# A change to a kernel

A Trainium2 kernel in raw Bass. Each change is traced through the code before it is run; then its result is given, and at the end why.

## The inputs

From the reference program:

~~~python
D_MODEL = 1024
BATCH = 1
SEQ = 512
DEPTH = 1
CHUNK = 64
HEAD_DIM = 64
CONV_GROUPS = 8
CONV_DIM = CONV_GROUPS * HEAD_DIM
RWKV_HEADS = 8
RWKV_DIM = RWKV_HEADS * HEAD_DIM
MIX_DIM = CONV_DIM + RWKV_DIM
CONV_K = 3
DECAY_RANK = 64
ICLR_RANK = 64
GATE_RANK = 160
D_FF = 2816
RWKV_COLS = 3 * RWKV_DIM + DECAY_RANK + ICLR_RANK + GATE_RANK
IN_COLS = 3 * CONV_DIM + RWKV_COLS
RMS_EPS = 1e-6
GN_EPS = HEAD_DIM * 1e-5
DEPTH_2 = 2
Q_BLOCK = 128
EPS = 1e-6
GLA_HEADS = 4
GLA_DK = 64
GLA_DV = 128
GLA_RANK = 16
GLA_TAU = 16.0
DSA_HEADS = 4
DSA_HD = 128
IDX_HEADS = 8
IDX_HD = 64
TOPK_MAX = 256
DIFF_HEADS = 4
DIFF_HD = 64
BR_W = 512
N_BRANCH = 3
N_IN = int(sum(SIZES))
SPLIT_AT = [int(s) for s in np.cumsum(SIZES)[:-1]]
F32 = jnp.float32
_drawn_inputs = setup_inputs
def setup_inputs(seed=0):
    out = dict(first_inputs(seed))
    for name, value in second_inputs(seed + 1).items():
        if name != "x":
            out[name + "_2"] = value
    return out
def setup_inputs(seed=0):
    import zlib
    import numpy as np
    out = dict(_drawn_inputs(seed))
    spreads = {}
    factors = {'w2': 2.688,
     'a0': 2.822,
     'k_k': 5.236,
     'k_a': 4.63,
     'lnx_w': 5.042,
     'lnx_b': 7.663,
     'post_mix_g': 2.888,
     'pre_ffn_g': 2.881,
     'ffn_conv_b': 4.502,
     'post_ffn_g': 4.039,
     'norm_g_2': 3.809,
     'gla_ba_2': 3.949,
     'gla_norm_g_2': 8.0,
     'dsa_qn_g_2': 8.0,
     'dsa_kn_g_2': 8.0,
     'diff_qn_g_2': 8.0,
     'diff_kn_g_2': 8.0,
     'diff_lq1_2': 4.373,
     'diff_lk1_2': 8.0,
     'diff_lq2_2': 3.369,
     'diff_lk2_2': 8.0}
    for name, (base, spread) in spreads.items():
        noise = np.random.default_rng([zlib.crc32(name.encode()), seed]).standard_normal(out[name].shape)
        drawn = base * np.exp(spread * noise) if base else spread * noise
        out[name] = __import__('jax').numpy.asarray(drawn.astype(out[name].dtype))
    for name, factor in factors.items():
        out[name] = (out[name] * factor).astype(out[name].dtype)
    return out
~~~

## The kernel

This version passes the check below. Parts that the changes do not touch are left out, as marked.

~~~python
import concourse.bass as bass
from concourse import mybir
F32 = mybir.dt.float32
F32R = mybir.dt.float32r
ALU = mybir.AluOpType
ACT = mybir.ActivationFunctionType
AX_X = mybir.AxisListType.X
P = 128
T = 512
D = 1024
TT = T // P
KT = D // P
# ... lines 13 to 16 left out
BR = 512
JT = BR // P
GN_EPS = 64 * 1e-5
DECAY = 0.6065306597126334
RS = 32
# ... lines 22 to 28 left out
    at, out = 0, {}
# ... lines 30 to 33 left out
ROW, ROWS = numbered((("pre_mix", 8), ("mu_r", 4), ("mu_k", 4), ("mu_v", 4), ("mu_wa", 1), ("mu_g", 2), ("w0", 4),
# ... lines 35 to 52 left out
        self.moved = {}
class Engine:
# ... lines 55 to 58 left out
    def key(self, step):
        return step if self.stage is None or step[0] in SHARED else (self.stage, step)
    def counted(self, step):
        self.n += 1
        step = self.key(step)
        assert step not in self.steps.found, step
        self.steps.found[step] = (self.name, self.n)
    def alias(self, step, same):
        self.steps.found[self.key(step)] = self.steps.found[self.key(same)]
    def moved(self, step, name, dmas):
        self.steps.moved[name] = self.steps.moved.get(name, 0) + 16 * dmas
        step = self.key(step)
        assert step not in self.steps.found, step
        self.steps.found[step] = (name, self.steps.moved[name])
    def at(self, step):
        known = self.steps.known
        return known.found[self.key(step)][1] if known else 0
# ... lines 76 to 81 left out
    def so_far(self):
        return self.n if self.steps.known else 0
    def wait_ge(self, sem, value):
        if self.covered.get(sem.name, 0) < value:
            self.covered[sem.name] = value
            self.eng.wait_ge(sem, value)
def lay_out(nc, A):
    m = Map()
    def place(name, shape, dt, at):
        return nc.alloc_sbuf_tensor_at(name, shape, dt, offset=at)
    def area(start):
        at = [start]
        def take(name, shape, dt=F32):
            n = 4
            for s in shape[1:]:
                n *= s
            t = place(name, shape, dt, at[0])
            at[0] += (n + 31) // 32 * 32
            assert at[0] <= nc.sbuf_usable_end // 32 * 32, (name, at[0])
            return t
        return take, at
    take, at = area(BASE)
# ... lines 104 to 113 left out
    m.ident = take("ident", [P, P])
# ... lines 115 to 126 left out
    take, at = area(m.arena)
# ... lines 128 to 138 left out
    m.Vt_at = at[0]
    m.Vt = take("v_tokens", [P, TT, BR])
    m.bv_at = at[0]
    m.bv = take("bonus_v", [P, JT, T])
    m.yT_at = at[0]
    m.yT = take("y_feats", [P, JT, T])
    m.ya_at = at[0]
# ... lines 146 to 152 stand in the diff
    shared = at[0]
    m.smask_w = place("score_masks_wide", [P, 2, P], F32, m.Vt_at)
    m.lmask_w = place("level_masks_wide", [P, LEVELS, P], F32, m.Vt_at + 8 * P)
    m.xn1 = place("x_normed", [P, TT, D], F32, m.APR_at)
    m.vq = place("v_feats", [P, JT, T], F32, m.yT_at)
    take, at = area(shared)
# ... lines 159 to 163 left out
    m.w1L = place("w_32_lo", [P, KT, 32], F32R, at[0])
# ... lines 165 to 169 left out
    for j, start in ((1, m.cu_at), (2, m.ya_at), (3, m.bv_at)):
        m.Ep.append(place(f"decay_pos{j}", [P, 2 * TT, CK + 1], F32, start))
        m.Em.append(place(f"decay_neg{j}", [P, 2 * TT, CK + 1], F32, start + 8 * TT * (CK + 1)))
    m.rn_at = at[0]
    m.rn = take("norm_rows", [P, T])
    m.gate = take("gates", [P, JT, T])
    m.rn2 = take("y_norm_rows", [P, P])
    m.yrH = take("y_rows_hi", [P, P], F32R)
    m.yrL = place("y_rows_lo", [P, P], F32R, m.prow_at)
# ... lines 179 to 185 stand in the diff
    m.wad = take("decay_iclr_lr", [P, T])
    m.gB = take("conv_gate", [P, 2, T])
    assert at[0] <= m.low_at + 4 * TT * D
    take, at = area(shared)
# ... lines 190 to 193 left out
    m.X = [take("inverse0", [P, 2 * JT, 2, CK]), place("inverse1", [P, 2 * JT, 2, CK], F32, bt_at)]
# ... lines 195 to 200 left out
    take, at = area(m.low_at)
# ... lines 202 to 214 left out
    take, at = area(m.APR_at)
# ... lines 216 to 226 left out
    take, at = area(m.arena)
# ... lines 228 to 233 left out
    take, at = area(m.arena)
# ... lines 235 to 242 left out
def constants(pool, m):
    q = pool.eng
    def step(ins, name):
        ins.then_inc(pool.done, 1)
# ... lines 247 to 293 left out
def split_hi(act, m, g, n):
# ... lines 295 to 298 left out
    act.eng.activation(m.wh[:, g % 2, 0:n], m.raw[:, g % 2, 0:n], ACT.Copy).then_inc(act.done, 1)
    act.counted(("w hi", g))
def split_hi_halves(act, m, g, n):
# ... lines 302 to 304 left out
    for half in range(2):
        c = slice(n // 2 * half, n // 2 * (half + 1))
        act.wait_ge(act.done, act.so_far())
        act.eng.activation(m.wh[:, g % 2, c], m.raw[:, g % 2, c], ACT.Copy).then_inc(act.done, 1)
        act.counted(("w hi", g) if half else ("w hi half", g))
def split_hi_half(act, m, g, n, half):
# ... lines 311 to 314 left out
    act.eng.activation(m.wh[:, g % 2, c], m.raw[:, g % 2, c], ACT.Copy).then_inc(act.done, 1)
    act.counted(("w hi", g) if half else ("w hi half", g))
def split_lo_halves(dve, m, g, n):
    for half in range(2):
# ... lines 319 to 321 left out
        dve.eng.tensor_tensor(m.wl[:, g % 2, c], m.raw[:, g % 2, c], m.wh[:, g % 2, c].bitcast(F32),
                              ALU.subtract).then_inc(dve.done, 1)
# ... lines 324 to 352 left out
    def key(self, step, *t):
        return ("seam", self.name, step) + t
# ... lines 355 to 376 left out
def seam_hi(act, m, seam, t):
    for q in range(2):
        act.wait_ge(act.done, act.so_far())
        act.wait_ge(act.sems["pe"], act.at(seam.key("turn", t, q)))
        act.eng.activation(m.hH[:, 4 * q:4 * q + 4, P * t:P * t + P],
                           m.PS[:, seam.bank(t, q), :].rearrange("p (a b) -> p a b", a=4), ACT.Copy).then_inc(act.done, 1)
        act.counted(seam.key("hi", t, q))
def seam_lo(dve, m, seam, t):
    for q in range(2):
# ... lines 386 to 388 left out
        dve.eng.tensor_tensor(m.hL[:, h[0], h[1]], m.PS[:, seam.bank(t, q), :].rearrange("p (a b) -> p a b", a=4),
                              m.hH[:, h[0], h[1]].bitcast(F32), ALU.subtract).then_inc(dve.done, 1)
        dve.counted(seam.key("lo", t, q))
def post_add(dve, m, seam, t):
# ... lines 393 to 397 left out
    dve.wait_ge(*dve.point(seam.key("post loaded")))
# ... lines 399 to 409 left out
def pre_norm(dve, m, seam, t):
# ... lines 411 to 415 left out
    dve.wait_ge(*dve.point(seam.key("pre loaded")))
    if t >= 2:
        dve.wait_ge(dve.sems["pe"], dve.at(seam.key("turn", t - 2, 1)))
# ... lines 419 to 426 left out
def split_rows(dve, m, rows, step):
    dve.wait_ge(dve.done, dve.so_far())
    dve.eng.tensor_copy(m.rnH[:, :], rows).then_inc(dve.done, 1)
    dve.counted((step, "hi"))
    dve.wait_ge(dve.done, dve.so_far())
    dve.eng.tensor_tensor(m.rnL[:, :], rows, m.rnH[:, :].bitcast(F32), ALU.subtract).then_inc(dve.done, 1)
# ... lines 433 to 436 left out
        last = pe.eng.matmul(out[q, :], m.ind[:, kind, q], x[:, j, :], start=begin, stop=end, skip_group_check=True)
# ... lines 438 to 460 left out
class Banks:
    def __init__(self, pe):
        self.pe, self.reader = pe, {}
    def use(self, bank, reader):
        if bank in self.reader:
            owner, value = self.reader[bank]
            self.pe.wait_ge(self.pe.sems[owner], value)
        known = self.pe.steps.known
        self.reader[bank] = known.found[self.pe.key(reader)] if known else ("pe", 0)
def turn(pe, m, banks, step, bank, reader, blocks, rows=P, at=0):
    banks.use(bank, reader)
    m.bank[pe.key(step)] = bank
    for i, b in enumerate(blocks):
        n = b.shape[1]
        last = pe.eng.transpose(m.PS[0:n, bank, rows * i:rows * i + rows], b, m.ident[at:at + rows, at:at + rows])
    last.then_inc(pe.done, 1)
    pe.counted(step)
# ... lines 478 to 483 left out
def mixer(m, A, done, sems, seam):
    pe_done, act_done, dve_done, pool_done = (done[n] for n in ("pe", "act", "dve", "pool"))
    PS = m.PS
# ... lines 487 to 500 left out
    params_loaded, frows_loaded, lr_loaded, g2_loaded, gain_loaded = (
        sems(n) for n in ("params_loaded", "frows_loaded", "lr_loaded", "g2_loaded", "gain_loaded"))
    def view(buf, p):
# ... lines 504 to 510 stand in the diff
    def bank(p, i):
        return i if p >= CONV else 2 * (p % 2) + i
    def tok(s):
        return slice(CK * s, CK * s + CK)
    def col(name, j=0, rows=P):
        return m.pcol[0:rows, ROW[name] + j:ROW[name] + j + 1]
    rowsrc = [(ROW["pre_mix"], A["pre_mix_g"].rearrange("l (a b) -> (l a) b", b=P)),
              (ROW["mu_r"], A["shift_mu"][:, 0:3 * BR + P].rearrange("l (a b) -> (l a) b", b=P)),
              (ROW["mu_g"], A["shift_mu"][:, 3 * BR + P:3 * BR + 2 * P]),
              (ROW["mu_g"] + 1, A["shift_mu"][:, 3 * BR + 2 * P:3 * BR + 2 * P + 32])]
    rowsrc += [(ROW[n], A[n].rearrange("l (a b) -> (l a) b", b=P)) for n in ("w0", "a0", "k_k", "k_a", "lnx_w", "lnx_b")]
# ... lines 522 to 528 left out
    def sync(E):
        sp = E.eng
        for t in range(TT):
            sp.dma_start(m.x1[:, t, :], A["x"][0, P * t:P * t + P, :]).then_inc(x_loaded[t], 16)
            E.moved(("x first", t), f"x_loaded{t}", 1)
        for p in range(NP):
            src, c, w = panels[p]
            s = src.rearrange("(k q) n -> q k n", q=P)
            if p == 1:
                sp.dma_start(m.w1[:, :, :], s[:, :, c:c + w]).then_inc(w1_loaded, 16)
# ... lines 539 to 543 left out
            if p < NPROJ:
                for k in (0, 4):
                    sp.dma_start(view(m.raw, p)[:, k:k + 4, :], s[:, k:k + 4, c:c + w]).then_inc(w_loaded[g % 2], 16)
            else:
                k0, c = JT * ((p - NPROJ) // 2), T * ((p - NPROJ) % 2)
                for k in (0, 2):
                    sp.dma_start(view(m.raw, p)[:, k:k + 2, :], s[:, k0 + k:k0 + k + 2, c:c + T]).then_inc(
                        w_loaded[g % 2], 16)
            E.moved(("w raw", g), f"w_loaded{g % 2}", 2)
            if p == NP - 1:
                E.wait_ge(pe_done, E.at(("score 23 mm", TT - 1)))
                E.wait_ge(pe_done, E.at(("score 1 mm", TT - 1)))
                E.wait_ge(pe_done, E.at(("turn bk", TT - 1, 1)))
# ... lines 557 to 565 left out
                for t in range(TT):
                    sp.dma_start(m.x[:, t, :], A["x"][0, P * t:P * t + P, :]).then_inc(x_loaded[t], 16)
                    E.moved(("x again", t), f"x_loaded{t}", 1)
                sp.dma_start(seam.post[:, :], A["post_mix_g"].partition_broadcast(P)).then_inc(gain_loaded, 16)
                sp.dma_start(seam.pre[:, :], A["pre_ffn_g"].partition_broadcast(P)).then_inc(gain_loaded, 16)
# ... lines 571 to 574 left out
    def tensor(E, banks):
# ... lines 576 to 582 left out
        def turned(step, reader, blocks, rows=P):
# ... lines 584 to 591 left out
        def panel(p, only=None):
            E.wait_ge(*E.point(("w lo", p)))
            H, L = view(m.wh, p), view(m.wl, p)
            for i in range((panels[p][2] + P - 1) // P):
# ... lines 596 to 598 left out
                b, c = 2 * (p % 2) + i, slice(P * i, P * i + n)
                banks.use(b, ("evac", p, i))
                project(E, m, (lambda k: H[:, k, c], lambda k: L[:, k, c]),
                        (lambda k: m.hH[:, k, :], lambda k: m.hL[:, k, :]), PS[0:n, b, :]).then_inc(pe_done, 1)
# ... lines 603 to 615 stand in the diff
        E.wait_ge(pool_done, E.at("constants"))
        turn(E, m, banks, "turn ind", 3, ("ind", 1), [m.ind[:, i, :] for i in range(4)])
        for j in range(4):
            banks.use(4 + j, ("n1", "lo", j))
        for t in range(TT):
            if t == TT - 2:
                E.wait_ge(*E.point("rows loaded"))
                turn(E, m, banks, "turn params", 2, "params", [m.prow[:, :]])
            E.wait_ge(*E.point(("n1", "xn a", t)))
            for j in range(4):
                last = pe.transpose(PS[:, 4 + j, P * t:P * t + P], m.xn1[:, t, P * j:P * j + P], m.ident[:, :])
# ... lines 627 to 667 left out
        E.wait_ge(*E.point("frows loaded"))
# ... lines 669 to 672 left out
        E.wait_ge(*E.point("lr loaded"))
# ... lines 674 to 678 left out
        panel(3, only=1)
        panel(4, only=0)
# ... lines 681 to 684 left out
        panel(4, only=1)
        panel(5, only=0)
# ... lines 687 to 690 left out
            b = m.bank[E.key(("rn spread", j))] = aux_bank(("kkn", j))
            spread.append((("rn spread", j), j, PS[:, b, :]))
# ... lines 693 to 700 stand in the diff
        for j in range(JT):
            E.wait_ge(dve_done, E.at(("rkr", j)))
            one(("bonus", j), ("bonus v", j), m.bd[:, :], m.sq[:, j, :])
        panel(CONV, only=1)
        def turn_v(c):
            E.wait_ge(dve_done, E.at(("q", NZ - 1)))
            turn(E, m, banks, ("turn v", c), (1, 1, 4, 5)[c], ("v tokens", c), [m.vq[:, j, P * c:P * c + P] for j in range(JT)])
        def y_mean(t, b):
            E.wait_ge(dve_done, E.at(("y", 2 * t + 1)))
            banks.use(b, ("y centred", t))
# ... lines 711 to 719 left out
        def y_spread(t, b):
            E.wait_ge(dve_done, E.at(("y rstd", t)))
            E.wait_ge(act_done, E.at(("spread rows", JT - 1)))
# ... lines 723 to 730 left out
        def fill(slot):
# ... lines 732 to 735 left out
            for p, i, k in steps:
# ... lines 737 to 740 left out
                H, L = view(m.wh, p), view(m.wl, p)
# ... lines 742 to 752 left out
        def out_part(q, t, ks):
            p, tt, k0 = NPROJ + q, slice(P * t, P * t + P), JT * (q // 2)
            H, L = view(m.wh, p), view(m.wl, p)
# ... lines 756 to 925 left out
        for before in [("prep", j) for j in range(JT)]:
# ... lines 927 to 999 left out
    def scalar(E):
# ... lines 1001 to 1035 left out
        act.activation(m.wh[:, FIRST, 0:half], m.raw[:, FIRST, 0:half], ACT.Copy).then_inc(act_done, 1)
        E.counted(("w hi half", FIRST))
        E.wait_ge(dve_done, E.at("params"))
        for j in range(KT):
            E.wait_ge(act_done, E.so_far())
            E.wait_ge(pe_done, E.at(("n1", "turn", j)))
            act.activation(m.hH[:, j, :], PS[:, 4 + j % 4, :], ACT.Copy, scale=col("pre_mix", j)).then_inc(act_done, 1)
# ... lines 1043 to 1045 left out
        act.activation(m.w1H[:, :, :], m.w1[:, :, :], ACT.Copy).then_inc(act_done, 1)
        E.counted("w1 hi")
        for i in range(2):
            E.wait_ge(act_done, E.so_far())
            E.wait_ge(pe_done, E.at("turn ind"))
            act.activation(m.indT[:, 2 * i:2 * i + 2, :].rearrange("p a b -> p (a b)"),
                           PS[:, m.bank[E.key("turn ind")], 2 * P * i:2 * P * i + 2 * P], ACT.Copy,
                           scale=(4 / RS, 2 / RS)[i]).then_inc(act_done, 1)
            E.counted(("ind", i))
        E.wait_ge(act_done, E.so_far())
        E.wait_ge(dve_done, E.at(("n1", "xn", 3)))
        act.dma_start(m.w2a2[0:64, :], A["w2"][0]).then_inc(lr_loaded, 16)
# ... lines 1058 to 1065 stand in the diff
        z = 0
        def shifted(n):
            nonlocal z
            for z in range(z, z + n):
                p, i, rows, mu, _ = ztiles[z]
# ... lines 1071 to 1075 left out
                act.activation(m.zs[0:rows, z % 2, 1:T + 1], PS[0:rows, bank(p, i), :], ACT.Copy,
                               scale=m.pcol[0:rows, mu:mu + 1]).then_inc(act_done, 1)
# ... lines 1078 to 1087 left out
        def sigmoids(j):
# ... lines 1089 to 1095 left out
            act.activation(m.BK[:, 0, j, :], PS[:, m.bank[E.key(("za", j))], :], ACT.Sigmoid,
# ... lines 1097 to 1100 left out
        E.wait_ge(act_done, E.so_far())
        E.wait_ge(dve_done, E.at(("q", 2)))
        act.activation(m.wad[0:64, :], m.wad[0:64, :], ACT.Tanh).then_inc(act_done, 1)
# ... lines 1104 to 1111 stand in the diff
        sigmoids(1)
        split(4)
        shifted(1)
# ... lines 1115 to 1135 left out
        def gates(j0):
            for j in (j0, j0 + 1):
                E.wait_ge(act_done, E.so_far())
                E.wait_ge(pe_done, E.at(("gate", j)))
                act.activation(m.gate[:, j, :], PS[:, m.bank[E.key(("gate", j))], :], ACT.Copy).then_inc(act_done, 1)
                E.counted(("gate out", j))
# ... lines 1142 to 1147 left out
        def evacuate(p, i):
            E.wait_ge(act_done, E.so_far())
            E.wait_ge(pe_done, E.at(("panel", p, i)))
            act.activation(m.gB[:, i, :], PS[:, bank(p, i), :], ACT.Copy).then_inc(act_done, 1)
# ... lines 1152 to 1156 left out
        def v_tokens(c):
            E.wait_ge(act_done, E.so_far())
            E.wait_ge(pe_done, E.at(("turn v", c)))
            act.activation(m.Vt[:, c, :], PS[:, m.bank[E.key(("turn v", c))], :], ACT.Copy).then_inc(act_done, 1)
# ... lines 1161 to 1171 left out
        def mix_hi(kind, part, t0, t1):
# ... lines 1173 to 1176 left out
            act.activation(m.hH[:, JT * kind:JT * kind + JT, tt], src[:, :, tt], ACT.Copy).then_inc(act_done, 1)
# ... lines 1178 to 1191 left out
        def spread_rows():
# ... lines 1193 to 1198 left out
            for j in range(JT):
                q = slice(RS * j, RS * j + RS)
                act.activation(m.spreadY[q, j, :], m.indT[q, HALF_Q, :].bitcast(F32), ACT.Copy).then_inc(act_done, 1)
                E.counted(("spread rows", j))
        def gate_scaled(j):
            E.wait_ge(act_done, E.so_far())
            E.wait_ge(dve_done, E.at(("bonus gated", j)))
            act.activation(m.gate[:, j, :], m.gate[:, j, :], ACT.Copy, scale=col("lnx_w", j)).then_inc(act_done, 1)
            E.counted(("gate scaled", j))
        def odd_ident(u):
            E.wait_ge(act_done, E.so_far())
            x = m.id64[:, 1:CK:2]
            act.activation(m.X[u][:, :, :, 1:CK:2].rearrange("p a e n -> p (a e) n"),
                           bass.AP(tensor=x.tensor, offset=x.offset, ap=[x.ap[0], [0, 4 * JT], x.ap[1]]),
                           ACT.Copy).then_inc(act_done, 1)
            E.counted(("X odd", u))
        def bk_tokens(c, q):
            E.wait_ge(act_done, E.so_far())
            E.wait_ge(pe_done, E.at(("turn bk", c, q)))
            dst = m.KT if q else m.BT[c % 2]
            act.activation(dst[:, :, :].rearrange("p j n -> p (j n)"), PS[:, m.bank[E.key(("turn bk", c, q))], :],
                           ACT.Copy).then_inc(act_done, 1)
            E.counted(("bk tokens", c, q))
        def inverse_t(c, l):
            E.wait_ge(act_done, E.so_far())
            E.wait_ge(pe_done, E.at(("XT mm", c, l)))
            act.activation(m.XT[c][:, :, :].rearrange("p h n -> p (h n)"), PS[:, m.bank[E.key(("XT mm", c, l))], :],
                           ACT.Copy).then_inc(act_done, 1)
            E.counted(("XT", c, l))
        def state_sa(s):
# ... lines 1229 to 1231 left out
            act.activation(m.sa[tok(d), :].rearrange("p (a n) -> p a n", a=2), PS[tok(d), TB:TB + 2, 0:256],
                           ACT.Copy).then_inc(act_done, 1)
            E.counted(("sa", s))
        def y_state(s):
            for e in range(2):
                E.wait_ge(act_done, E.so_far())
                E.wait_ge(pe_done, E.at(("y state mm", s)))
                act.activation(m.yT[tok(e), :, tok(s)],
                               PS[tok(1 - e), KR + 1 - s % 2, 256:512].rearrange("p (j n) -> p j n", j=JT),
                               ACT.Copy).then_inc(act_done, 1)
# ... lines 1242 to 1305 left out
    def vector(E):
# ... lines 1307 to 1365 left out
        def shifted(n):
            nonlocal z
            for _ in range(n):
                p, i, rows, mu, dst = ztiles[z]
# ... lines 1370 to 1504 left out
        def tap(p, i, k):
# ... lines 1506 to 1508 left out
            if k == 2:
                ins = dve.tensor_scalar(cv, cu, w, None, ALU.mult)
            else:
                n = 2 - k
                ins = dve.scalar_tensor_tensor(cv[:, n:T], cu[:, 0:T - n], w, cv[:, n:T], ALU.mult, ALU.add)
# ... lines 1514 to 1758 left out
def ffn(m, A, done, sems, seam, after, base):
    pe_done, act_done, dve_done, pool_done = (done[n] for n in ("pe", "act", "dve", "pool"))
    PS = m.PS
# ... lines 1762 to 1771 left out
    def sync(E):
        sp = E.eng
# ... lines 1774 to 1803 left out
    def tensor(E, banks):
        pe = E.eng
        def up(p, i, tt, last):
            H, L = up_view(m.wh, p % 2), up_view(m.wl, p % 2)
            if p < 2:
                H, L = (m.first_up[p][n][:, :].rearrange("p (k n) -> p k n", k=KT) for n in (1, 2))
# ... lines 1810 to 1812 left out
            ins = project(E, m, (lambda k: H[:, k, c], lambda k: L[:, k, c]),
# ... lines 1814 to 1834 left out
        def down(kk, t, k):
            H, L = dn_view(m.wh, kk % 2), dn_view(m.wl, kk % 2)
# ... lines 1837 to 1869 left out
    def scalar(E):
# ... lines 1871 to 1901 left out
        for kk in range(2, DN):
# ... lines 1903 to 1907 left out
            act.activation(m.gH[:, kk % 2, :, :], m.G[:, 2 * kk:2 * kk + 2, :], ACT.Copy).then_inc(act_done, 1)
# ... lines 1909 to 1916 left out
    def vector(E):
# ... lines 1918 to 1957 left out
        for kk in range(2, DN):
            E.wait_ge(dve_done, E.so_far())
            E.wait_ge(act_done, E.at(("g hi", kk)))
            dve.tensor_tensor(m.gL[:, kk % 2, :, :], m.G[:, 2 * kk:2 * kk + 2, :], m.gH[:, kk % 2, :, :].bitcast(F32),
                              ALU.subtract).then_inc(dve_done, 1)
# ... lines 1963 to 1974 left out
COL, N_IN = numbered(_WIDTHS)
LROW, LROWS = numbered((("norm", KT), ("gla", 1), ("dsa_q", 1), ("dsa_k", 1), ("diff_q", 1), ("diff_k", 1)))
NH = 4
IH = 8
CH = T // 64
RANK = 16
LOWS = RANK + IH
# ... lines 1982 to 1986 left out
def lay_out_layers(nc, m):
    at = [m.arena]
    def take(name, shape, dt=F32, over=None):
        n = 4
        for s in shape[1:]:
            n *= s
        start = at[0] if over is None else over
        t = nc.alloc_sbuf_tensor_at(name, shape, dt, offset=start)
        if over is None:
            at[0] += (n + 31) // 32 * 32
            assert at[0] <= nc.sbuf_usable_end // 32 * 32, (name, at[0])
        return t
# ... lines 1999 to 2003 left out
    m.la = take("gla_log_decay", [P, TT, 256], over=mg + 8 * KB)
    m.gt = take("gla_tmp", [P, TT, 256], over=mg + 12 * KB)
# ... lines 2006 to 2011 left out
    m.gv = take("gla_v_tokens", [P, TT, BR], over=yh)
# ... lines 2013 to 2031 left out
    m.rn3 = take("norm_rows3", [P, T], over=pt)
    m.lam_in = take("lambda_in", [P, 4, 64], over=pt + 2 * KB)
# ... lines 2034 to 2041 stand in the diff
    for i, n, lo_at, hi_at in ((0, PANEL, o - 4 * KB, q + 8 * KB), (1, KT * LOWP, spare, spare + 4 * KT * LOWP),
                               (2, PANEL, o - 4 * KB + 8 * PANEL, o - 4 * KB + 4 * PANEL)):
        m.first.append((take(f"first_raw{i}", [P, n], F32, over=lo_at), take(f"spare_hi{i}", [P, n], F32R, over=hi_at),
                        take(f"spare_lo{i}", [P, n], F32R, over=lo_at)))
    assert spare + 8 * KT * LOWP <= pt + 2 * KB
    at[0], end = m.fcol_at, at[0]
# ... lines 2048 to 2051 left out
    m.iw = take("index_weights", [P, TT, IH])
# ... lines 2053 to 2056 left out
def layer(m, A, out, done, sems, l, base, seam, after):
    pe_done, act_done, dve_done, pool_done = (done[n] for n in ("pe", "act", "dve", "pool"))
    PS = m.PS
    w_loaded = sems("w_loaded0"), sems("w_loaded1")
    first_loaded = [sems(f"first_loaded{i}") for i in range(3)]
    rows_loaded, small_loaded, gain_loaded, stored = (sems(n) for n in ("rows_loaded", "small_loaded", "gain_loaded", "stored"))
# ... lines 2063 to 2072 left out
    gv = token_pair("gv", "w_in_2", COL["gv"])
    iq, gq, gz = full("iq", 2), full("gq", 1), full("gz", 2)
# ... lines 2075 to 2106 left out
    def final(p):
        if p in wide:
            return order(p)[-1]
        return 0 if len(tiles(p)) == 1 else 1
    def bank(p, i):
        if p in gv:
            return (2, 3, 5, 6)[i]
        if p in wide:
            return 4 + i if outs[0] <= p <= outs[1] else i
        if p == gk[0]:
# ... lines 2117 to 2122 stand in the diff
    def logit_bank(u, c):
# ... lines 2124 to 2131 stand in the diff
    for pair, dst in ((gv, m.gv), (cv, m.V), (bv, m.V)):
        tokdst[pair[1]] = dst
    tokdst[gk[0]] = m.gk
    featdst = {}
    for i in range(2):
        for ps, dst, scale, fn in ((iq, m.iqH, 1.0, ACT.Copy), (gz, m.gz, 1.0, ACT.Silu), (cq, m.Q, 1.0, ACT.Copy),
                                   (ck, m.K, 1.0, ACT.Copy), (cz, m.Z, 1.0, ACT.Silu), (bq, m.Q, 1.0, ACT.Copy),
                                   (bk, m.K, 1.0, ACT.Copy), (bz, m.Z, 1.0, ACT.Silu)):
# ... lines 2140 to 2147 left out
        at = P * sum(range(2, i + 1))
# ... lines 2149 to 2153 left out
    def sync(E):
        sp = E.eng
        def rows_in():
            rows = [(LROW["norm"], KT, 0, A["norm_g_2"][l:l + 1, :].rearrange("l (a b) -> (l a) b", b=P)),
# ... lines 2158 to 2160 left out
            for c in (0, 64):
                rows += [(LROW["diff_q"], 1, c, A["diff_qn_g_2"][l:l + 1, :]),
                         (LROW["diff_k"], 1, c, A["diff_kn_g_2"][l:l + 1, :])]
            for r, n, c, src in rows:
                sp.dma_start(m.lrow[r:r + n, c:c + src.shape[1]], src).then_inc(rows_loaded, 16)
            E.moved("rows", "rows_loaded", len(rows))
            for i, n in enumerate(("diff_lq1_2", "diff_lk1_2", "diff_lq2_2", "diff_lk2_2")):
# ... lines 2168 to 2176 stand in the diff
            if p == 0 and l:
                E.wait_ge(dve_done, E.before(l - 1, ("dsa lo", NH - 1)))
            if p >= 3:
# ... lines 2180 to 2182 left out
            loaded = w_loaded[(base + p) % 2]
            if p < 3:
                v = m.first[p][0][:, :].rearrange("p (k n) -> p k n", k=panels[p].kt)
                name, loaded = f"first_loaded{p}", first_loaded[p]
            pieces, kt, k0 = panels[p].pieces, panels[p].kt, panels[p].k0
            ks = kt if len(pieces) > 1 else kt // 2
            for src, c, w in pieces:
                for k in range(0, kt, ks):
# ... lines 2191 to 2194 left out
                    sp.dma_start(v[:, k:k + ks, at:at + w],
                                 s.rearrange("(k q) n -> q k n", q=P)).then_inc(loaded, 16)
# ... lines 2197 to 2203 left out
            if p == NP - 1 and after:
                E.wait_ge(pe_done, E.at(("Lpanel", mergeB + 7, 1)))
                sp.dma_start(after.pre[:, :], A["norm_g_2"][l + 1:l + 2, :].partition_broadcast(P)).then_inc(gain_loaded, 16)
                E.moved(after.key("pre loaded"), "gain_loaded", 1)
        if not after:
            for t in range(TT):
                E.wait_ge(dve_done, E.at(("x", t)))
                sp.dma_start(out[0, P * t:P * t + P, :], m.x[:, t, :]).then_inc(stored, 16)
            sp.wait_ge(stored, 16 * TT)
    def gpsimd(E):
        pool = E.eng
        def step(ins, name):
            ins.then_inc(pool_done, 1)
# ... lines 2217 to 2228 left out
    def tensor(E, banks):
        pe = E.eng
        def start(step, b, reader):
            banks.use(b, reader)
            m.bank[E.key(step)] = b
            return PS[:, b, :]
        def panel(p, only=None, half=None):
            a = panels[p]
            E.wait_ge(*E.point(("w lo", base + p)))
            H, W = hi_view(p), lo_view(p)
# ... lines 2239 to 2256 left out
        def key_tokens(t):
# ... lines 2258 to 2261 left out
            H, W = hi_view(p), lo_view(p)
# ... lines 2263 to 2271 left out
        def tokens_part(p, t, k):
            a = panels[p]
            H, W = hi_view(p), lo_view(p)
# ... lines 2275 to 2278 left out
        def token_panel(p, only=None):
            E.wait_ge(*E.point(("w lo", base + p)))
            for t in order(p):
                if only is not None and t not in only:
                    continue
                if p in pairs:
                    banks.use(bank(p, t), ("Levac", pairs[p], t))
                for k in range(KT // 2):
                    last = tokens_part(p, t, k)
                last.then_inc(pe_done, 1)
                E.counted(("Lpanel", p, t))
                if t == order(p)[-1]:
                    E.alias(("w used", base + p), ("Lpanel", p, t))
# ... lines 2292 to 2306 left out
        def index_dots(n):
            i, first = batches[n]
            E.wait_ge(dve_done, E.at(("Levac", iq[first // 4], 1)))
# ... lines 2310 to 2359 left out
        for half in range(2):
# ... lines 2361 to 2372 left out
            else:
                key_tokens(0)
                key_tokens(1)
                panel(lows, half=0)
                seam_turn(E, m, banks, seam, 2)
                seam_turn(E, m, banks, seam, 3)
                token_panel(gv[0], (0, 1))
        token_panel(gv[0], (2, 3) if seam.post is not None else None)
        token_panel(gv[1], (0, 1))
# ... lines 2382 to 2398 stand in the diff
        for g in range(2):
            o = start(("later", g), 4 + g, ("kdec", g))
            last = pe.matmul(o, m.later[:, :], m.la[:, 2 * g:2 * g + 2, :].rearrange("p a b -> p (a b)"),
# ... lines 2402 to 2405 left out
        for f in range(2):
            for t in range(TT):
                last = pe.matmul(o[:, CH * f + 2 * t:CH * f + 2 * t + 2], m.la[:, t, P * f:P * f + P],
                                 m.ind[:, HALF_Q, 0:RS // 4 + 1:RS // 4], start=True, stop=True)
        last.then_inc(pe_done, 1)
        E.counted("total")
        panel(iq[0], only=1)
        E.wait_ge(act_done, E.at(("Levac", gv[1], TT - 1)))
# ... lines 2414 to 2425 left out
        panel(iq[1], only=0)
        panel(iq[1], only=1)
# ... lines 2428 to 2471 left out
        panel(mergeA, only=0)
# ... lines 2473 to 2504 left out
        panel(mergeC, only=0)
# ... lines 2506 to 2540 left out
    def scalar(E):
        act = E.eng
        def high(p):
            if p < NP:
# ... lines 2545 to 2547 left out
                act.activation(m.wh[:, (base + p) % 2, 0:size(p)], m.raw[:, (base + p) % 2, 0:size(p)],
                               ACT.Copy).then_inc(act_done, 1)
                E.counted(("w hi", base + p))
        def evac(p, i):
# ... lines 2552 to 2556 left out
            if p == lows:
                for half in range(2):
                    act.activation(m.ikH[64 * half:64 * half + 64, :], PS[0:64, b, :], ACT.Copy).then_inc(act_done, 1)
# ... lines 2560 to 2566 stand in the diff
            else:
                dst, scale, fn = featdst[p, i]
                ins = act.activation(dst, PS[0:tiles(p)[i], b, queries(p)], fn, scale=scale)
            ins.then_inc(act_done, 1)
            E.counted("low rows" if p == lows else ("query hi", p, i) if p in iq else ("Levac", p, i))
        def relus(batch):
            i, first = batches[batch]
            vis = P * (i + 1)
            for h in range(first, first + IH // 2):
# ... lines 2576 to 2595 left out
        def exps(u, pf, comps, scale):
# ... lines 2597 to 2603 left out
            for c in comps:
# ... lines 2605 to 2610 left out
                ins = act.activation(dst, src, ACT.Exp, bias=m.st[:, u % 2, 2 + c:3 + c], scale=scale,
                                     accum_out=m.st[:, u % 2, 4 + c:5 + c])
                ins.then_inc(act_done, 1)
# ... lines 2614 to 2616 left out
        def probs_t(u, pf):
# ... lines 2618 to 2623 left out
            act.activation(m.PT[:, u % 2, 0:vis], PS[:, 6, 0:vis], ACT.Copy).then_inc(act_done, 1)
            E.counted((pf + "pt", u))
        def head_out(u, pf):
# ... lines 2627 to 2629 left out
            act.activation(m.O[:, h, P * i:P * i + P], PS[:, out_bank(u), 0:P], ACT.Copy).then_inc(act_done, 1)
            E.counted((pf + "out", u))
        def gate(p, i):
# ... lines 2633 to 2642 left out
        def branch_hi(tag, ready):
            for h in range(NH):
                E.wait_ge(act_done, E.so_far())
                E.wait_ge(dve_done, E.at((ready, h)))
                act.activation(m.yH[:, h, :], m.O[:, h, :], ACT.Copy).then_inc(act_done, 1)
                E.counted((tag, h))
        def token_evac(p, only=None):
            for t in order(p):
# ... lines 2651 to 2654 left out
                act.activation(tokdst[p][:, t, :], PS[:, bank(p, t), :], ACT.Copy).then_inc(act_done, 1)
# ... lines 2656 to 2694 left out
        E.wait_ge(dve_done, E.at("lambda sums"))
        act.activation(m.lam[:, 2:4], m.lam[:, 0:2], ACT.Exp).then_inc(act_done, 1)
        E.counted("lambda exps")
# ... lines 2698 to 2705 stand in the diff
        E.counted("z exp")
        E.wait_ge(act_done, E.so_far())
        act.activation(m.gt[:, :, :], m.gt[:, :, :], ACT.Ln, bias=m.eps[:, 1:2], scale=1.0).then_inc(act_done, 1)
        E.counted("z ln")
        token_evac(gv[1])
        high(gv[1] + 2)
        for g in range(2):
            E.wait_ge(act_done, E.so_far())
            E.wait_ge(pe_done, E.at(("later", g)))
            E.wait_ge(dve_done, E.at(("la", 1)))
            act.activation(m.gt[:, 2 * g:2 * g + 2, :], PS[:, 4 + g, :].rearrange("p (a b) -> p a b", a=2),
# ... lines 2717 to 2747 left out
        for h in range(NH):
            E.wait_ge(act_done, E.so_far())
            E.wait_ge(pe_done, E.at(("o", h)))
            act.activation(m.O[:, h, :], PS[:, 4 + h, :], ACT.Copy, scale=lname("gla")).then_inc(act_done, 1)
# ... lines 2752 to 2833 left out
        def merged_hi(j):
            E.wait_ge(act_done, E.so_far())
            E.wait_ge(dve_done, E.at(("gated", mergeB, j)))
            act.activation(m.hH[:, j, :], m.mg[:, j, :], ACT.Copy).then_inc(act_done, 1)
# ... lines 2838 to 2850 left out
    def vector(E):
        dve = E.eng
        def low(p):
# ... lines 2854 to 2883 left out
        def scores(batch):
            i, first = batches[batch]
            vis = P * (i + 1)
            for h in range(first, first + IH // 2):
# ... lines 2888 to 2891 left out
                if h == 0:
                    ins = dve.tensor_scalar(s, r, w, None, ALU.mult)
                else:
                    ins = dve.scalar_tensor_tensor(s, r, w, s, ALU.mult, ALU.add)
# ... lines 2896 to 2911 left out
        def bias(i):
            s = score(i)
            E.wait_ge(dve_done, E.so_far())
            dve.tensor_scalar(s, s, TAKEN, 1.0, ALU.is_equal, ALU.subtract).then_inc(dve_done, 1)
# ... lines 2916 to 2919 left out
        def rows(step, need):
# ... lines 2921 to 2932 left out
        def softmax_max(u, pf):
# ... lines 2934 to 2947 left out
            if pf == "d":
                ins = dve.tensor_reduce(st[:, 0:2], PS[:, logit_bank(u, 0):logit_bank(u, 0) + 2, 0:vis], AX_X,
                                        ALU.max)
            elif i == 0:
                ins = dve.tensor_reduce(st[:, 0:1], PS[:, 4 + u % 2, 0:vis], AX_X, ALU.max)
            else:
# ... lines 2954 to 2956 left out
                ins = dve.tensor_tensor_reduce(m.Px[:, u % 2, 0, 0:vis], PS[:, 4 + u % 2, 0:vis], score(i),
                                               1.0, -3e38, ALU.add, ALU.max, st[:, 0:1])
            ins.then_inc(dve_done, 1)
# ... lines 2960 to 2982 left out
        def gated(p, i):
# ... lines 2984 to 2992 left out
            if base == mergeA:
                ins = dve.tensor_scalar(g, s, 0.5, None, ALU.mult)
            else:
                ins = dve.scalar_tensor_tensor(g, s, 0.5, g, ALU.mult, ALU.add)
            ins.then_inc(dve_done, 1)
            E.counted(("gated", base, 2 * r + i))
        def branch_lo(tag, hi):
            for h in range(NH):
                E.wait_ge(dve_done, E.so_far())
                E.wait_ge(act_done, E.at((hi, h)))
                dve.tensor_tensor(m.yL[:, h, :], m.O[:, h, :], m.yH[:, h, :].bitcast(F32),
                                  ALU.subtract).then_inc(dve_done, 1)
# ... lines 3005 to 3035 left out
        E.wait_ge(pe_done, E.at("turn lrow"))
        dve.tensor_copy(m.lcol[:, 0:LROWS], PS[:, 0, 0:LROWS]).then_inc(dve_done, 1)
        E.counted("lcol")
        E.wait_ge(*E.point("small"))
# ... lines 3040 to 3046 left out
        dve.tensor_copy(m.lc[:, :], m.lamc[:, l, :]).then_inc(dve_done, 1)
        E.counted("lambda const")
        E.wait_ge(dve_done, E.so_far())
        E.wait_ge(pe_done, E.at("turn iw"))
        dve.tensor_scalar(m.iw[:, :, :],
                          PS[:, 1, 0:TT * (RANK + IH)].rearrange("p (t n) -> p t n", t=TT)[:, :, RANK:],
                          64 ** -0.5 * IH ** -0.5, None, ALU.mult).then_inc(dve_done, 1)
        E.counted("iw")
        E.wait_ge(dve_done, E.so_far())
        E.wait_ge(act_done, E.at("lambda exps"))
        dve.tensor_tensor(m.lam[:, 4:5], m.lam[:, 3:4], m.lam[:, 2:3], ALU.subtract).then_inc(dve_done, 1)
        E.counted("lambda diff")
        E.wait_ge(dve_done, E.so_far())
        dve.tensor_tensor(m.lam[:, 5:6], m.lam[:, 4:5], m.lc[:, 0:1], ALU.subtract).then_inc(dve_done, 1)
        E.counted("lambda")
# ... lines 3062 to 3069 stand in the diff
        E.wait_ge(act_done, E.at(("Levac", gk[0], 1)))
        for g in range(2):
# ... lines 3072 to 3074 left out
            dve.tensor_tensor(s, s, m.gt[:, 2 * g:2 * g + 2, :], ALU.mult).then_inc(dve_done, 1)
# ... lines 3076 to 3078 left out
        for c in range(CH):
            for f in range(2):
# ... lines 3081 to 3083 left out
                if c == 0:
                    ins = dve.tensor_copy(m.St[:, f, 0, :], u)
                else:
                    ins = dve.scalar_tensor_tensor(m.St[:, f, c, :], m.St[:, f, c - 1, :], m.dec[:, f, c:c + 1], u,
                                                   ALU.mult, ALU.add)
                ins.then_inc(dve_done, 1)
# ... lines 3090 to 3251 left out
    m.PS = nc.alloc_psum_tensor("psum", [P, 8, T], F32)
    m.bank = {}
# ... lines 3254 to 3297 left out
def kernel(**inputs):
# ... lines 3299 to 3302 left out
    def write(known):
        nc = _bacc.Bacc("TRN2", target_bir_lowering=False, num_devices=1)
        arrays, A = {}, {}
        for name in _INS:
            a = _np.ascontiguousarray(inputs[name])
            arrays[f"in_{name}_dram"] = a
            A[name] = nc.dram_tensor(f"in_{name}_dram", a.shape, _mybir.dt.from_np(a.dtype), kind="ExternalInput").ap()
# ... lines 3310 to 3317 left out
~~~

## The check

Each version is built for the chip and then run in the instruction-level simulator with its race detector on. The run must end, and the outputs must be finite and agree with the reference within bounds. A version can fail by a data race, a semaphore race, a deadlock, NaN or inf, wrong values, a read of memory that it has not written, or a refusal by the build. The simulator fills memory that was never written with NaN and refuses most reads of bytes that still belong to an earlier tile.

## Change 1, to the kernel above

~~~diff
--- before.py
+++ after.py
@@ -146,7 +146,7 @@
     m.ya = take("conv_out", [P, JT, T])
     m.gd_at = at[0]
     m.gd = take("gate_lr", [P, T])
-    m.gd2 = take("gate_lr2", [32, T])
+    m.gd2 = take("gate_lr2", [P, T])
     m.fac = take("state_factor", [P, JT, 2 * TT])
     m.S = take("state", [P, 2, JT, CK])
     m.stmp = take("state_tmp", [P, JT, CK])
@@ -179,7 +179,7 @@
     m.ysq = place("y_squares", [P, JT, P], F32, m.gd_at)
     m.spreadY = place("y_row_spreads", [P, JT, P], F32R, m.gd_at + 4 * T)
     m.g2a = place("g2_a", [P, BR], F32, m.Vt_at + 4 * 2 * BR)
-    m.g2b = place("g2_b", [32, BR], F32, m.Vt_at + 4 * 3 * BR)
+    m.g2b = place("g2_b", [P, P], F32, m.Vt_at + 4 * 3 * BR)
     take, at = area(m.low_at)
     m.sq = take("squares", [P, JT, T])
     m.w2a2 = take("w2_a2", [P, BR])
@@ -504,7 +504,7 @@
         kt = JT if p >= NPROJ else KT
         return buf[:, FIRST if p == 0 else p % 2, 0:KT * panels[p][2]].rearrange("p (k n) -> p k n", k=kt)
     ztiles = [(0, 0, P, ROW["mu_wa"], m.wad[:, :]), (0, 1, P, ROW["mu_g"], m.gd[:, :]),
-               (1, 0, 32, ROW["mu_g"] + 1, m.gd2[:, :])]
+               (1, 0, 32, ROW["mu_g"] + 1, m.gd2[0:RS, :])]
     for p0, mu, dst in ((2, "mu_k", m.BK[:, 1]), (4, "mu_r", m.APR[:, 1]), (6, "mu_v", m.vq[:, :])):
         ztiles += [(p0 + j // 2, j % 2, P, ROW[mu] + j, dst[:, j, :]) for j in range(JT)]
     NZ = len(ztiles)
@@ -603,13 +603,13 @@
                 E.counted(("panel", p, i))
                 if P * i + n == panels[p][2]:
                     E.alias(("w used", p), ("panel", p, i))
-        def gates(j0):
-            for j in (j0, j0 + 1):
+        def gates():
+            for j in range(JT):
                 b = m.bank[E.key(("gate", j))] = aux_bank(("gate out", j))
                 pe.matmul(PS[:, b, :], m.g2a[:, P * j:P * j + P], m.gd[:, :], start=True, stop=False)
-            for j in (j0, j0 + 1):
-                b = m.bank[E.key(("gate", j))]
-                pe.matmul(PS[:, b, :], m.g2b[:, P * j:P * j + P], m.gd2[:, :], start=False,
+            for j in range(JT):
+                r = slice(RS * j, RS * j + RS)
+                pe.matmul(PS[:, m.bank[E.key(("gate", j))], :], m.g2b[r, :], m.gd2[r, :], start=False,
                           stop=True).then_inc(pe_done, 1)
                 E.counted(("gate", j))
         E.wait_ge(pool_done, E.at("ident"))
@@ -693,8 +693,8 @@
         quarter_spread(E, m, HALF_Q, spread)
         panel(5, only=1)
         E.wait_ge(*E.point("g2 loaded"))
-        gates(0)
-        gates(2)
+        E.wait_ge(act_done, E.at(("gd2", 0)))
+        gates()
         panel(6)
         panel(7)
         panel(CONV, only=0)
@@ -1058,8 +1058,9 @@
         act.dma_start(m.w2a2[64:P, :], A["a2"][0]).then_inc(lr_loaded, 16)
         E.moved("lr loaded", "lr_loaded", 2)
         act.dma_start(m.g2a[:, :], A["g2"][0, 0:P, :]).then_inc(g2_loaded, 16)
-        act.dma_start(m.g2b[:, :], A["g2"][0, P:P + 32, :]).then_inc(g2_loaded, 16)
-        E.moved("g2 loaded", "g2_loaded", 2)
+        for j in range(JT):
+            act.dma_start(m.g2b[RS * j:RS * j + RS, :], A["g2"][0, P:P + RS, P * j:P * j + P]).then_inc(g2_loaded, 16)
+        E.moved("g2 loaded", "g2_loaded", 1 + JT)
         for b, r, src in frowsrc:
             act.dma_start(m.frow[r:r + src.shape[0], b, :], src).then_inc(frows_loaded, 16)
         E.moved("frows loaded", "frows_loaded", len(frowsrc))
@@ -1104,8 +1105,11 @@
         E.counted("tanh")
         act.activation(m.gd[:, :], m.gd[:, :], ACT.Sigmoid).then_inc(act_done, 1)
         E.counted("gd")
-        act.activation(m.gd2[:, :], m.gd2[:, :], ACT.Sigmoid).then_inc(act_done, 1)
-        E.counted("gd2")
+        for j in (1, 2, 3, 0):
+            if j == 0:
+                E.wait_ge(act_done, E.so_far())
+            act.activation(m.gd2[RS * j:RS * j + RS, :], m.gd2[0:RS, :], ACT.Sigmoid).then_inc(act_done, 1)
+            E.counted(("gd2", j))
         split(3)
         shifted(2)
         sigmoids(0)
@@ -2034,8 +2038,8 @@
     m.lamt = take("lambda_tmp", [P, 2, 64], over=pt + 3 * KB)
     m.lrow = take("layer_rows", [LROWS, P], over=pt + 7 * KB // 2)
     m.sc = take("index_scores", [P, P * sum(range(2, TT + 1))])
-    m.lw = take("lowrank_iw", [LOWS + LOWS // 3, T])
-    m.wa2 = take("gla_wa2", [LOWS + LOWS // 3, 256])
+    m.lw = take("lowrank_iw", [P, P])
+    m.wa2 = take("gla_wa2", [P, 256])
     m.later = m.bd
     spare = o - 4 * KB + 3 * 4 * PANEL
     m.first = []
@@ -2117,6 +2121,8 @@
             return 4 * i
         if p == lows:
             return 1
+        if p in iq:
+            return 2 + i if p == iq[0] else i
         if mergeA <= p < mergeA + 8 or mergeC <= p < mergeC + 8:
             return i
         return 2 * (p % 2) + i
@@ -2124,8 +2130,9 @@
         return 4 + c if u % 2 == 0 else 2 + c
     def out_bank(u):
         return 5 if u == NU - 1 else 7
-    def z_bank(g):
-        return 4 + 3 * g
+    z_banks = (4, 7, 0, 1)
+    def z_pair(g):
+        return PS[:, 0:2, 0:256] if g else PS[:, 4:8:3, 0:256]
     def queries(p):
         return slice(P, T) if p in iq else slice(0, T)
     tokdst = {}
@@ -2168,9 +2175,11 @@
                 sp.dma_start(m.lam_in[:, i, :], A[n][l:l + 1, :].partition_broadcast(P)).then_inc(small_loaded, 16)
             if l == 0:
                 E.wait_ge(pool_done, E.at("low ones"))
-            sp.dma_start(m.wa2[0:RANK, :], A["gla_wa2_2"][l, :, :]).then_inc(small_loaded, 16)
-            sp.dma_start(m.wa2[LOWS:LOWS + 1, :], A["gla_ba_2"][l:l + 1, :]).then_inc(small_loaded, 16)
-            E.moved("small", "small_loaded", 6)
+            for t in range(TT):
+                r = RS * t
+                sp.dma_start(m.wa2[r:r + RANK, :], A["gla_wa2_2"][l, :, :]).then_inc(small_loaded, 16)
+                sp.dma_start(m.wa2[r + LOWS:r + LOWS + 1, :], A["gla_ba_2"][l:l + 1, :]).then_inc(small_loaded, 16)
+            E.moved("small", "small_loaded", 4 + 2 * TT)
         for p in (0, 2, 1, *range(3, NP)):
             if p == 0 and l == 0:
                 E.wait_ge(dve_done, E.before(None, ("G", FT - 1)))
@@ -2382,17 +2391,21 @@
         E.wait_ge(*E.point("rows"))
         turn(E, m, banks, "turn lrow", 0, "lcol", [m.lrow[:, :]], rows=LROWS)
         E.wait_ge(act_done, E.at("low rows"))
-        turn(E, m, banks, "turn iw", 1, "iw", [m.lw[0:LOWS, P * t:P * t + P] for t in range(TT)],
-             rows=RANK + IH)
+        banks.use(1, "iw")
+        for t in range(TT):
+            r = slice(RS * t, RS * t + LOWS)
+            last = pe.transpose(PS[:, 1, LOWS * t:LOWS * t + LOWS], m.lw[r, :], m.ident[r, r])
+        last.then_inc(pe_done, 1)
+        E.counted("turn iw")
         E.wait_ge(*E.point("small"))
-        for g in range(2):
-            o = start(("z", g), z_bank(g), ("la", g))
-            for q in range(2):
-                t = 2 * g + q
-                oo = o[:, 256 * q:256 * q + 256]
-                last = pe.matmul(oo, m.lw[:, P * t:P * t + P], m.wa2[:, :], start=True, stop=True)
-            last.then_inc(pe_done, 1)
-            E.counted(("z", g))
+        for t in range(TT):
+            banks.use(z_banks[t], ("la", t // 2))
+        for t in range(TT):
+            r = slice(RS * t, RS * t + RS)
+            last = pe.matmul(PS[:, z_banks[t], 0:256], m.lw[r, :], m.wa2[r, :], start=True, stop=True)
+            if t % 2:
+                last.then_inc(pe_done, 1)
+                E.counted(("z", t // 2))
         token_panel(gv[1], (2, 3))
         panel(iq[0], only=0)
         E.wait_ge(dve_done, E.at(("la", 1)))
@@ -2560,7 +2573,11 @@
                     E.counted(("ik hi", half))
                 if l == 0:
                     E.wait_ge(pool_done, E.at("low ones"))
-                ins = act.activation(m.lw[0:LOWS, :], PS[64:64 + LOWS, b, :], ACT.Copy)
+                for t in range(TT):
+                    ins = act.activation(m.lw[RS * t:RS * t + LOWS, :], PS[64:64 + LOWS, b, P * t:P * t + P], ACT.Copy)
+                    if t < TT - 1:
+                        ins.then_inc(act_done, 1)
+                        E.counted(("low rows", t))
             elif panels[p].tokens:
                 ins = act.activation(tokdst[p][:, 2 * i:2 * i + 2, :],
                                      PS[:, b, :].rearrange("p (a b) -> p a b", a=2), ACT.Copy)
@@ -2698,8 +2715,7 @@
         for g in range(2):
             E.wait_ge(act_done, E.so_far())
             E.wait_ge(pe_done, E.at(("z", g)))
-            act.activation(m.gt[:, 2 * g:2 * g + 2, :], PS[:, z_bank(g), :].rearrange("p (a b) -> p a b", a=2),
-                           ACT.Abs).then_inc(act_done, 1)
+            act.activation(m.gt[:, 2 * g:2 * g + 2, :], z_pair(g), ACT.Abs).then_inc(act_done, 1)
             E.counted(("z abs", g))
         E.wait_ge(act_done, E.so_far())
         act.activation(m.gt[:, :, :], m.gt[:, :, :], ACT.Exp, scale=-1.0).then_inc(act_done, 1)
@@ -3062,8 +3078,7 @@
         E.wait_ge(dve_done, E.so_far())
         E.wait_ge(act_done, E.at("z ln"))
         for g in range(2):
-            dve.scalar_tensor_tensor(m.la[:, 2 * g:2 * g + 2, :],
-                                     PS[:, z_bank(g), :].rearrange("p (a b) -> p a b", a=2), 0.0, m.gt[:, 2 * g:2 * g + 2, :], ALU.min, ALU.subtract).then_inc(dve_done, 1)
+            dve.scalar_tensor_tensor(m.la[:, 2 * g:2 * g + 2, :], z_pair(g), 0.0, m.gt[:, 2 * g:2 * g + 2, :], ALU.min, ALU.subtract).then_inc(dve_done, 1)
             E.counted(("la", g))
         low(gv[1] + 2)
         E.wait_ge(dve_done, E.so_far())
~~~

### Trace

1. The hunks, in order.
   - `gate_lr2` becomes `[P, T]`, and `g2_b` becomes `[P, P]` at the same offset.
   - `ztiles` writes `m.gd2[0:RS, :]`.
   - `gates()` opens four banks with K=128 matmuls, then closes each with a K=32 matmul on row strip `RS*j`.
   - The tensor queue waits for `("gd2", 0)` and calls `gates()` once.
   - `g2b` is loaded by four DMAs, and the count is `1 + JT`.
   - The ScalarE sigmoid runs four times, in the order 1, 2, 3, 0.
   - `lw` becomes `[P, P]` and `wa2` becomes `[P, 256]`.
   - The `iq` panels get banks 2+i and i. The z banks become 4, 7, 0, 1, read through `z_pair`.
   - The `wa2` DMAs are repeated for four strips, and the count is `4 + 2 * TT`.
   - The `iw` transposes and z matmuls run on four row strips.
   - The low-row evacuation has four pieces, and the abs and la reads go through `z_pair`.

2. Space. A `take` counts only `shape[1:]`, so `gd2` still takes 2048 bytes per partition. `g2b` shrinks from 2048 to 512 bytes at `Vt_at + 6144`, inside the 8192 bytes of `Vt`; `g2a` ends at 6144. `lw` falls from 2048 to 512 bytes and `wa2` stays at 1024. No area grows.

3. Are all four strips of `gd2` written before they are read? The vector queue fills rows 0–31, and ScalarE waits for `("q", 2)` before the tanh that precedes these lines. Trip j=1 writes rows 32–63 from rows 0–31, j=2 writes 64–95 and j=3 writes 96–127. Trip j=0 works in place, and `E.wait_ge(act_done, E.so_far())` holds it until those three reads are complete. TensorE waits for `("gd2", 0)`, counted last, so all four strips and the earlier `gd` are covered.

4. Is the gate algebra right? Strip j of `g2b` receives `A["g2"][0, P:P + RS, P * j:P * j + P]`, a [32, 128] block. Both operands of the strip matmul begin at 32j, and its output has 128 partitions × 512 columns. That is the old second product for group j. Five DMAs give 80, which matches `"g2_loaded", 1 + JT`.

5. Can opening four gate banks before closing any of them block? That needs `aux_bank` to have four banks, and its body is left out. The `rn spread` lines call `aux_bank(("kkn", j))` and collect the results before `quarter_spread`, which points to several open banks, though the loop head is also left out. No printed line shows a repeat. If the banks are four, each row strip writes its own bank, so the row-tile warning for PSUM is not met here. The full-array matmuls issue first, and matmuls complete in program order.

6. `spreadY` lies over `gd2`. `spread_rows` writes it on ScalarE, and the waits there are left out. The overlap already covered all 2048 bytes of rows 0–31, and the last gate matmul is still `("gate", 3)`. Nothing printed shows the overwrite coming early.

7. `lw` and `wa2` contents. The evacuation writes `m.lw[RS * t:RS * t + LOWS, :]` with LOWS = 24. Trip t=0 fills rows 0–23 from columns 0–127, t=1 fills 32–55, and t=3 fills 96–119 from columns 384–511. Input starts at partition 64 and outputs at 0, 32, 64, 96. The z matmul reads 32 rows per strip, so rows 24–31 of each strip must come from the pool's `"low ones"` step, whose lines are left out. ScalarE and sync both wait for it in layer 0. Whether it covers the taller tiles cannot be read here.

8. Counts in that part. Trips 0–2 increment and count `("low rows", t)`; the last piece falls through to the common `ins.then_inc(act_done, 1)` and counts `"low rows"`. The small DMAs number 4 + 8 = 12, so 192 on `small_loaded`, matching `moved`.

9. z matmuls. For t = 0, 1, 2, 3 the strips are 0, 32, 64, 96 and the banks 4, 7, 0, 1, each bank different. `z_pair(0)` selects banks 4 and 7 and `z_pair(1)` banks 0 and 1, matching t = 0, 1 and 2, 3. Increments fall on t=1 and t=3. Bank 0 waits for `lcol` and bank 1 for `iw`. VectorE issues both before `la`, so these waits form no cycle. The old single-strip form put two token blocks in one bank; these four strips avoid that.

10. `iq` banks. `iq[0]` takes banks 2 and 3, whose latest visible reader is the evacuation of `gv[1]`, which ScalarE performs after `z ln` without needing `iq`. `iq[1]` takes 0 and 1, after `la`. `banks.use` waits for each reader, and no cycle appears in printed lines.

11. `iw` transposes. The lines are `r = slice(RS * t, RS * t + LOWS)` and `pe.transpose(PS[:, 1, LOWS * t:LOWS * t + LOWS], m.lw[r, :], m.ident[r, r])`. Trip 0 reads partitions 0–23, trip 1 reads 32–55 and trip 3 reads 96–119. Columns are 0–23, 24–47 and 72–95, and the identity block on the diagonal is right, so the values are right in isolation. The reader slices 4 × 24 columns of bank 1, which agrees.

12. Can these four run at once? Before, every block used rows from partition 0, so all four stood on one row tile. Now they stand on row tiles 0, 32, 64 and 96, and all write bank 1 on all 128 partitions. The Trainium skill's tensor engine page says matmuls on different row groups run concurrently, with starts about 4 ns apart. Its PSUM page says different row tiles cannot access one PSUM bank at the same time, that software must synchronise them, and that two writes from different row tiles of one tiling mode into one bank × quadrant raise a collision; disjoint columns do not help.

13. Does any line separate them? `banks.use(1, "iw")` runs once, before the loop. Inside the loop there is no wait and no increment; `last.then_inc(pe_done, 1)` comes after trip 3. In-order issue and completion do not stop the streams from overlapping. The conflict stays open, in each layer. A transpose is a matmul with a transpose mode, and the skill gives no exemption from this rule.

14. Weighing. The gate strips and z strips each have their own bank as far as the printed lines show, and the counts agree. Unseen `aux_bank` and `"low ones"` lines carry a smaller risk. The fault met first is the run of four transposes from four row tiles into bank 1 with nothing between them. The forecast is a PSUM bank conflict, with the remaining doubt being whether the check treats such short transposes as overlapping.

Verdict before the run: it fails with a data race (chance of passing: 36 in 100).

### Result

The version failed with a data race.

~~~text
PsumBankConflict: PSUM bank conflict (core 0): PE WRITE(psum) and the earlier PE WRITE(psum) both use PSUM bank 1, partitions 0-31, and nothing orders them: the earlier instruction is PE instruction #4461 and engine PE is only synchronized with PE instructions through #4411. PSUM collision: two Tensor Engine matmuls from different row tiles (stationary operands at SBUF partitions 0 and 32, tiling mode 32x128) write the same PSUM bank quadrant (partitions 0-127 and 0-127) without ordering. The PE array runs different row tiles of one tiling mode concurrently; on trn2 this is NRT error 1004 (PSUM_COLLISION) at 4 or more fp32 columns per matmul and silently wrong sums at 1-2 columns.
Prior Instruction I-5614 :  PE Matmult wait:S[dve_done]>=541 out=[dt.float32@psum_set+512:[[4096, 128], [1, 24]]] in=[dt.float32@ident_56_set:[[128, 24], [1, 24]], dt.float32@lowrank_iw_188_set:[[128, 24], [1, 128]]] start_tensor_calc=True stop_tensor_calc=True is_transpose=True tile_size=(32, 128) tile_position=(0, 0) 
Current Instruction I-5615 :  PE Matmult out=[dt.float32@psum_set+536:[[4096, 128], [1, 24]]] in=[dt.float32@ident_56_set+4128:[[128, 24], [1, 24]], dt.float32@lowrank_iw_188_set+4096:[[128, 24], [1, 128]]] start_tensor_calc=True stop_tensor_calc=True is_transpose=True tile_size=(32, 128) tile_position=(32, 0) 
~~~

## Trying a fix

Steps 12 and 13 found it: I-5614 and I-5615 are trips 0 and 1 of the `iw` loop, at positions (0, 0) and (32, 0), writing columns 0–23 and 24–47 of bank 1. One full 128-row transpose of `lw` removes the separate row tiles; `iw` must then read blocks 32 columns apart.

~~~diff
--- before.py
+++ after.py
@@ -2392,10 +2392,5 @@
         turn(E, m, banks, "turn lrow", 0, "lcol", [m.lrow[:, :]], rows=LROWS)
         E.wait_ge(act_done, E.at("low rows"))
-        banks.use(1, "iw")
-        for t in range(TT):
-            r = slice(RS * t, RS * t + LOWS)
-            last = pe.transpose(PS[:, 1, LOWS * t:LOWS * t + LOWS], m.lw[r, :], m.ident[r, r])
-        last.then_inc(pe_done, 1)
-        E.counted("turn iw")
+        turn(E, m, banks, "turn iw", 1, "iw", [m.lw[:, :]])
         E.wait_ge(*E.point("small"))
         for t in range(TT):
@@ -3066,5 +3061,5 @@
         E.wait_ge(pe_done, E.at("turn iw"))
         dve.tensor_scalar(m.iw[:, :, :],
-                          PS[:, 1, 0:TT * (RANK + IH)].rearrange("p (t n) -> p t n", t=TT)[:, :, RANK:],
+                          PS[:, 1, 0:P].rearrange("p (t n) -> p t n", t=TT)[:, :, RANK:LOWS],
                           64 ** -0.5 * IH ** -0.5, None, ALU.mult).then_inc(dve_done, 1)
         E.counted("iw")
~~~

One transpose writes 128 columns of bank 1, so no second row tile meets it there. Block t starts at column 32t, and `RANK:LOWS` picks its eight index weights. There is still one increment and one reader, so counts hold. The transpose also reads rows 24–31 of each strip, which the z matmuls read anyway. The left-out `"low ones"` lines and the later `iq` banks could hide a second fault; the risk is moderate. Chance of passing: 79 in 100.

The patched version passed the check.

The pass confirms the cause. The patch cures the fault: one transpose writes all four blocks, so no other row tile writes beside it. The z matmul for t=3 also writes bank 1, from row strip 96, but `banks.use` first makes TensorE wait for the `iw` read, which itself waits for the transpose. It gives up four separate strip transposes there, while the z and gate strips stay. The two hunks depend on each other and were tested together. The forecast's doubts about `"low ones"` and the `iq` banks rested on left-out lines; the patched version was not run on a chip.

## Why change 1 failed

The rule that decides the case is on the Trainium skill's PSUM page: different row tiles of one tiling mode may not write one PSUM bank in the same quadrant together without ordering, even in disjoint columns. Before the change every block came from `m.lw[0:LOWS, ...]`, so all four transposes stood on one row tile and queue order was enough.

A chip can meet this fault too: the skill reports error 1004 at four or more fp32 columns, and each write here has 24.

The trace in hindsight. The forecast was right. Steps 11 to 13 decided it, and they hold.

Recounted: rows 0–23, 32–55 and 96–119; columns 0–23, 24–47 and 72–95; five gate DMAs giving 80; twelve small DMAs giving 192.

The result settles the doubt in step 14 about short transposes: the check treats 24-column transposes as conflicting.

Step 5 rested on the left-out `aux_bank`, step 6 on the unseen waits of `spread_rows`, step 7 on the unseen `"low ones"`. The patched version keeps those parts of the change and passed, so the check met no fault there.

To carry over. When transposes or matmuls are moved from one row strip to several, check that no two row tiles of one tiling mode write the same PSUM bank and quadrant unless a wait or an explicit drain separates them. Disjoint columns and in-order completion do not order writes from different row tiles into one bank quadrant.
